# A change to a kernel

A Trainium2 kernel in Tile. Each change is traced through the code before it is run; then its result is given, and at the end why.

## The inputs

From the reference program:

~~~python
D_MODEL = 2048
BATCH = 1
SEQ = 256
DEPTH = 1
MIX_WIDTH = D_MODEL // 2
N_BRANCHES = 3
EPS = 1e-6
CHUNK = 128
GM_WIDTH = MIX_WIDTH
GM_GROUP_CH = 128
GM_GROUPS = GM_WIDTH // GM_GROUP_CH
S5_WIDTH = MIX_WIDTH
S5_GROUP_CH = 16
S5_GROUPS = S5_WIDTH // S5_GROUP_CH
S5_STATE = 64
DT_MIN = 1e-3
DT_MAX = 1e-1
SB_WIDTH = MIX_WIDTH
SB_HEAD_DIM = 128
SB_HEADS = SB_WIDTH // SB_HEAD_DIM
SB_BLOCK = 128
PROJ_COLS = 2 * GM_WIDTH + S5_WIDTH + 3 * SB_WIDTH + N_BRANCHES * D_MODEL
D_FF = 4 * D_MODEL
CHUNK_2 = 64
D_A = 768
K_A = 31
POOL_WINDOWS = (2, 4, 8, 16)
N_POOL_GROUPS = 4
POOL_GROUP = 128
D_B = N_POOL_GROUPS * POOL_GROUP
D_C = 768
K_C = 3
D_IN = 2 * D_A + D_B + 3 * D_C
N_BRANCH = 3
D_FF_2 = 4 * D_MODEL
_first_inputs = second_inputs
_narrow_inputs = second_inputs
_drawn_inputs = setup_inputs
def setup_inputs(seed=0):
    out = dict(first_inputs(seed))
    for name, value in second_inputs(seed + 1).items():
        if name != "x":
            out[name + "_2"] = value
    return out
def setup_inputs(seed=0):
    import zlib
    import numpy as np
    out = dict(_drawn_inputs(seed))
    spreads = {}
    factors = {'gm_norm_g': 3.339,
     's5_lambda_re': 64.0,
     's5_lambda_im': 30.184,
     's5_log_dt': 30.168,
     's5_b_re': 42.136,
     's5_b_im': 42.216,
     's5_c_re': 41.984,
     's5_c_im': 41.72,
     's5_b_glu': 29.852}
    for name, (base, spread) in spreads.items():
        noise = np.random.default_rng([zlib.crc32(name.encode()), seed]).standard_normal(out[name].shape)
        drawn = base * np.exp(spread * noise) if base else spread * noise
        out[name] = __import__('jax').numpy.asarray(drawn.astype(out[name].dtype))
    for name, factor in factors.items():
        out[name] = (out[name] * factor).astype(out[name].dtype)
    return out
~~~

## The kernel

This version passes the check below. Parts that the changes do not touch are left out, as marked.

~~~python
import math
from contextlib import ExitStack
import numpy as np
import concourse.bass as bass
import concourse.tile as tile
from concourse import mybir
from concourse._compat import with_exitstack
F32 = mybir.dt.float32
F32R = mybir.dt.float32r
I32 = mybir.dt.int32
AF = mybir.ActivationFunctionType
ALU = mybir.AluOpType
PSUM = bass.MemoryType.PSUM
P = 128
# ... lines 15 to 25 stand in the diff
    ("s5_d", 8), ("b_glu", 8), ("g2", 16), ("gf", 16), ("gmix", 16), ("b_gate2", 48),
    ("b_glu2", 12), ("wdwa", 186), ("bdwa", 6), ("lng", 6), ("lnb", 6), ("pscale", 4),
    ("wdwc", 18), ("gmlp", 16), ("gfin", 16),
]
# ... lines 30 to 43 left out
def plan():
    units = []
    def full(arr, col, key, kt=KT, k0=0):
        s = [(arr, k0 + k, col, key) for k in range(kt)]
        for i in range(0, kt, SLOTS):
            units.append(s[i:i + SLOTS])
# ... lines 50 to 81 left out
    for f in range(2):
        for m in range(32):
            full("w_mlp_in", 32 * f + m, ("mi%d" % f, m))
        for m in range(16):
            full("w_mlp_out", m, ("mo%d" % f, m), 32, 32 * f)
    for j in range(6):
        full("w_in_2", 6 + j, ("zg", j))
        full("w_in_2", j, ("zv", j))
    for j in range(6):
        full("w_in_2", 22 + j, ("gc", j))
        full("w_in_2", 28 + j, ("xv", j))
# ... lines 93 to 111 stand in the diff
        for m in range(32):
            full("w_up_2", 32 * f + m, ("up%d" % f, m))
        for m in range(16):
# ... lines 115 to 126 stand in the diff
        self.names = 0
# ... lines 128 to 141 stand in the diff
        self.tt(out, a, b, ALU.add)
    def sub(self, out, a, b):
        self.tt(out, a, b, ALU.subtract)
    def ts(self, out, a, s1, op0, s2=None, op1=None):
        if op1 is None:
# ... lines 147 to 156 stand in the diff
        self.nc.scalar.copy(out, in_)
    def mm(self, out, lhsT, rhs, start=True, stop=True):
        self.nc.tensor.matmul(out, lhsT, rhs, start=start, stop=stop)
    def tp(self, out, in_):
        self.nc.tensor.transpose(out, in_, self.C("ident"))
    def V(self, name, i=0, w=1):
        o = VOFF[name] + i
        return self.vec[:, o:o + w]
    def C(self, name):
        o = COFF[name]
        return self.cst[:, o:o + dict(CST)[name]]
    def b1(self, nm="b1"):
        return self.pb1.tile([P, T], F32, tag="b1", name=self.nm(nm), bufs=self.nb1)
# ... lines 170 to 173 left out
    def give(self, what, n=1):
        self.free[what] += n
    def bps(self):
        yield from self.take("bg")
        return self.pps.tile([P, 512], F32, tag="bg", name=self.nm("bg"), bufs=4)
# ... lines 179 to 181 left out
    def to_hl(self, v, which="hl", scale=None):
        t = self.hl(which)
        hi, lo = t[:, 0:T], t[:, T:2 * T]
        if scale is None:
            self.cp(hi, v)
            self.sub(lo, v, hi.bitcast(F32))
        else:
            self.act(hi, v, AF.Copy, scale=scale)
            self.stt(lo, v, scale, hi.bitcast(F32), ALU.mult, ALU.subtract)
        return t
    def spawn(self, gen, last=False):
        self.bgs.append([gen, 0, last])
        self.bgs.sort(key=lambda e: e[2])
    def run_bg(self, credit, force=False):
# ... lines 196 to 208 left out
        return self.vcost - v0
    def need(self, d, k):
        i = 0
        while k not in d:
            if i == 0 and DEBUG:
                print("forced", k, "at unit", self.n)
            i += 1
            assert i < 2000, k
            self.run_bg(0, force=True)
        return d[k]
    def rstd(self, out, ps, n, give=True):
        v, t = self.b1("rv"), self.b1("rt")
        self.ts(v, ps, 1.0 / n, ALU.mult, EPS, ALU.add)
        if give:
            self.give("bg")
        yield 1
        self.act(t, v, AF.Sqrt)
        yield 1
        self.nc.vector.reciprocal(out, t)
        self.vcost += 400
        for _ in range(2):
            self.mul(t, out, out)
            yield 0
            self.stt(t, t, -0.5, v, ALU.mult, ALU.mult)
            yield 0
            self.stt(out, t, 1.5, out, ALU.add, ALU.mult)
            yield 0
    def colsum(self, src):
        ps = yield from self.bps()
        self.mm(ps[:, 0:T], self.C("ones"), src)
        return ps[:, 0:T]
    def ss_feed(self, key, v, first, scale=None):
        kw = {} if scale is None else {"scale": scale}
# ... lines 242 to 244 left out
        else:
            t = self.b1("sq")
            self.act(t, v, AF.Square, **kw)
            self.add(self.SS[key], self.SS[key], t)
    def norm_gen(self, key, n=D):
        ps = yield from self.colsum(self.SS[key])
        yield 1
        r = self.b1("r")
        yield from self.rstd(r, ps, n)
        self.R[key] = r
# ... lines 255 to 261 stand in the diff
        if n >= len(self.units):
            return
        raw = self.raws[n // GRP][:, (n % GRP) * UW:(n % GRP + 1) * UW]
        hi = self.pw.tile([P, UW], F32R, tag="hi", name=self.nm("hi"), bufs=3)
        lo = self.pw.tile([P, UW], F32R, tag="lo", name=self.nm("lo"), bufs=3)
        self.cp(hi, raw)
        c = UW - self.pool_cols
        self.nc.vector.tensor_tensor(out=lo[:, 0:c], in0=raw[:, 0:c], in1=hi[:, 0:c].bitcast(F32), op=ALU.subtract)
        if c < UW:
            self.nc.gpsimd.tensor_tensor(out=lo[:, c:], in0=raw[:, c:], in1=hi[:, c:].bitcast(F32), op=ALU.subtract)
        self.split_ns = 70 + 1.04 * c
        self.w[n] = (hi, lo)
    def matmuls(self, n):
        hi, lo = self.w.pop(n)
        for s, (_, k, _, key) in enumerate(self.units[n]):
            if key not in self.ps:
                self.ps[key] = [self.pps.tile([P, T], F32, tag="mm", name=self.nm("mm"), bufs=4,
# ... lines 279 to 283 left out
            xh, xl = x[:, 0:T], x[:, T:2 * T]
# ... lines 285 to 291 left out
    def rhs(self, key, k):
# ... lines 293 to 301 left out
        if g == "glu":
            return self.need(self.g5h, k)
        if g in ("wo", "o2"):
            return self.mg[k]
        if g[:2] in ("mi", "up"):
            return self.h2[k]
        if g[:2] in ("mo", "dn"):
            return self.ff[k % 32]
        if g in ("zg", "zv", "gc", "xv", "gb", "zb", "gg0", "gg1", "gg2"):
            return self.h3[k]
        return self.need({"ao": self.za, "bo": self.zb, "co": self.zc}[g], k)
    def evac(self, key, ps):
        g, m = key
        getattr(self, "ev_" + g.rstrip("0123456789") if g not in ("s5", "o2") else "ev_" + g)(g, m, ps)
    def scaled(self, ps, r, nm):
        t = self.b1(nm)
# ... lines 318 to 326 stand in the diff
    def ev_v(self, g, m, ps):
        self.ev_q(g, m, ps)
        self.spawn(self.attention(m))
    def ev_gv(self, g, m, ps):
        self.gv[m] = self.scaled(ps, "x", "gv")
        if m == 7:
            self.spawn(self.gmlp())
    def ev_gu(self, g, m, ps):
        t = self.scaled(ps, "x", "gu")
        self.gu_raw[m] = t
# ... lines 337 to 343 left out
        self.sg[g[2], m] = t
    def ev_br(self, g, m, ps):
# ... lines 346 to 349 left out
        elif g == "br2":
            self.add(self.pm[m], self.pm[m], t)
            if m == 15:
                self.br_done = True
        else:
            if m == 0:
                self.phase2()
            p = self.pm.pop(m)
            self.add(t, t, p)
            self.mg[m] = self.to_hl(t, "hlb")
# ... lines 360 to 369 stand in the diff
        x = self.x1[m]
        self.add(x, x, ps)
        self.h2[m] = self.to_hl(x, "hl", self.V("g2", m))
        self.ss_feed("h2", x, m == 0)
        if m == 15:
            self.spawn(self.norm_gen("h2"))
    def ff_feed(self, r, m, ps):
        t = self.b1("ff")
        self.stt(t, ps, 0.0, self.need(self.R, r), ALU.max, ALU.mult)
# ... lines 379 to 382 left out
    def ev_mo(self, g, m, ps):
        x = self.x1[m]
        self.add(x, x, ps)
        if g == "mo1":
            self.h3[m] = self.to_hl(x, "hl", self.gfm[:, m:m + 1])
            self.ss_feed("n1", x, m == 0)
            self.ss_feed("n2", x, m == 0, self.V("gf", m))
            if m == 15:
                self.spawn(self.norm_mid())
    def norm_mid(self):
        p1 = yield from self.colsum(self.SS["n1"])
        p2 = yield from self.colsum(self.SS["n2"])
        yield 1
        ra, rb = self.b1("ra"), self.b1("rb")
        yield from self.rstd(ra, p1, D)
        t = self.b1("t")
        self.mul(t, ra, ra)
        self.mul(t, t, p2)
        self.give("bg")
        yield 0
        yield from self.rstd(rb, t, D, False)
        self.mul(rb, rb, ra)
        self.R["h3"] = rb
        yield 0
        for m in range(16):
            x = self.x1[m]
            self.stt(x, x, self.V("gf", m), ra, ALU.mult, ALU.mult)
            yield 0
        self.y_ready[0] = True
    def ev_zg(self, g, m, ps):
        t = self.scaled(ps, "h3", "zg")
        self.act(t, t, AF.Sigmoid, bias=self.V("b_glu2", 6 + m))
        self.sg["z", m] = t
    def ev_zv(self, g, m, ps):
        t = self.scaled(ps, "h3", "zv")
        u = self.pad("ua", 30)
        self.stt(u[:, 30:30 + T], t, self.V("b_glu2", m), self.sg.pop(("z", m)), ALU.add, ALU.mult)
        self.spawn(self.conv_a(m, u), True)
    def pad(self, nm, w):
        t = self.pc.tile([P, 30 + T], F32, tag="pad", name=self.nm(nm), bufs=8)
        self.nc.gpsimd.memset(t[:, 0:w], 0.0)
        return t
# ... lines 425 to 441 left out
        ps = yield from self.colsum(s)
# ... lines 443 to 453 left out
        ps = yield from self.colsum(self.SS["ln"])
# ... lines 455 to 467 left out
        self.sg[g, m] = self.scaled(ps, "h3", "gc")
# ... lines 469 to 489 left out
    def pool_b(self, j, u):
        w = POOL_W[j]
        cur, step = u, 1
        while step < w:
            nxt = self.pc.tile([P, 30 + T], F32, tag="pad", name=self.nm("pl"), bufs=8)
            lo = 2 * step - 1
            self.add(nxt[:, lo:16 + T], cur[:, lo:16 + T], cur[:, lo - step:16 + T - step])
            cur, step = nxt, 2 * step
# ... lines 498 to 500 left out
        t = self.b1("pl")
        self.stt(t, s, 1.0 / w, u[:, 16:16 + T], ALU.mult, ALU.subtract)
        yield 2
        ps = (yield from self.bps())[:, 0:T]
        self.mm(ps, self.wgrp[:, j, :], t)
        yield 1
        self.zb[j] = self.to_hl(ps, "hl", self.V("pscale", j))
        self.give("bg")
    def ev_gg(self, g, m, ps):
# ... lines 510 to 527 stand in the diff
        x = self.x1[m]
        self.add(x, x, ps)
        self.h2[m] = self.to_hl(x, "hl", self.V("gmlp", m))
        self.ss_feed("h4", x, m == 0)
        if m == 15:
            self.spawn(self.norm_gen("h4"))
    def ev_up(self, g, m, ps):
        self.ff_feed("h4", m, ps)
# ... lines 536 to 554 left out
    def attention(self, h):
# ... lines 556 to 564 left out
        def at(nm):
            return self.pa.tile([P, 384], F32, tag="at", name=self.nm(nm), bufs=6)
        z, l, lp = at("z"), at("l"), at("lp")
        vs = self.b1("vs")
# ... lines 569 to 591 left out
        self.mul(lp, lp, self.C("mask"))
        yield 2
        op = yield from self.bps()
        self.mm(op[:, 0:128], vs[:, 0:128], lp[:, 0:128])
        self.mm(op[:, 128:256], vs[:, 0:128], lp[:, 128:256], True, False)
        self.mm(op[:, 128:256], vs[:, 128:256], lp[:, 256:384], False, True)
        yield 1
        self.yc[h] = self.to_hl(op[:, 0:256])
# ... lines 600 to 607 stand in the diff
            self.act(self.gv[j], self.gv[j], AF.Gelu_apprx_tanh)
        yield 1
        for j in range(8):
            self.ss_feed("gm", self.gv[j], j == 0)
            yield 0
        self.mul(w, w, self.C("causal").unsqueeze(1).to_broadcast([P, 8, 128]))
        yield 1
        ps = yield from self.colsum(self.SS["gm"])
# ... lines 616 to 618 left out
        for j in range(8):
            v = self.gv[j]
            self.stt(v, v, self.V("gm_g", j), r, ALU.mult, ALU.mult)
            yield 0
        yield 1
        vs = [None] * 4
        for i in range(4):
            p = yield from self.bps()
            for a in range(4):
# ... lines 628 to 634 stand in the diff
            p = yield from self.bps()
            for a in range(4):
                j = 2 * i + a // 2
                self.mm(p[:, a * 128:(a + 1) * 128], vs[i][:, a * 128:(a + 1) * 128], w[:, j, :])
            yield 1
            for a in range(2):
                j = 2 * i + a
                t = self.gv.pop(j)
# ... lines 643 to 652 left out
    def vexp(self, out, x, t1, t2, ti):
        self.ts(t1, x, -87.0, ALU.max, 88.0, ALU.min)
        self.ts(t2, t1, 1.4426950408889634, ALU.mult, 12582912.0, ALU.add)
        self.ts(t2, t2, 12582912.0, ALU.subtract)
        self.stt(t1, t2, -0.693145751953125, t1, ALU.mult, ALU.add)
        self.stt(t1, t2, -1.42860682030941723212e-6, t1, ALU.mult, ALU.add)
        self.ts(t2, t2, 127.0, ALU.add, 8388608.0, ALU.mult)
        self.nc.vector.tensor_copy(ti, t2)
        c = [1.0 / math.factorial(i) for i in range(8)]
        self.ts(t2, t1, c[7], ALU.mult)
        for i in range(6, 0, -1):
            self.stt(t2, t2, c[i], t1, ALU.add, ALU.mult)
# ... lines 665 to 680 stand in the diff
        self.vexp(mag, th, t1, t2, sti)
        yield 0
        self.mul(th, lim, dt)
        self.ts(n, th, 1.0 / (2 * math.pi), ALU.mult, 12582912.0, ALU.add)
        self.ts(n, n, 12582912.0, ALU.subtract)
        c1 = 6.28125
        c2 = float(np.frombuffer((np.array([2 * math.pi - c1], np.float32).view(np.uint32)
                                  & np.uint32(0xFFFFF000)).tobytes(), np.float32)[0])
        c3 = 2 * math.pi - c1 - c2
        for cc in (c1, c2, c3):
# ... lines 691 to 705 left out
        AR, AI = self.AR, self.AI
# ... lines 707 to 716 left out
        self.nc.vector.reciprocal(q, t1)
        self.ts(n, are, 1.0, ALU.subtract)
        self.mul(t1, n, lre)
        self.mul(t2, aim, lim)
        self.add(t1, t1, t2)
        self.mul(self.K[:, 0, :], t1, q)
        yield 0
        self.mul(t1, aim, lre)
        self.mul(t2, n, lim)
# ... lines 726 to 837 stand in the diff
            self.run_bg(0, force=True)
        self.ctx_a.close()
        self.phlb = self.ctx.enter_context(self.tc.tile_pool(name="hlb", bufs=1))
        self.pc = self.ctx.enter_context(self.tc.tile_pool(name="pc", bufs=1))
        self.wgrp = self.pc.tile([P, 4, 128], F32, tag="wgrp", name="wgrp", bufs=1)
        self.nc.gpsimd.dma_start(out=self.wgrp, in_=self.wgrpd)
        self.gfm = self.pc.tile([P, 16], F32, tag="gfm", name="gfm", bufs=1)
        self.mul(self.gfm, self.V("gf", 0, 16), self.V("gmix", 0, 16))
    def start(self):
        nc = self.nc
        xs = self.pa.tile([P, 16, T], F32, tag="S", name="xs", bufs=1)
# ... lines 849 to 859 stand in the diff
            if i % 2 == 0:
# ... lines 861 to 867 stand in the diff
                nc.gpsimd.tensor_tensor(out=sq[i], in0=sq[i - 1], in1=sq[i], op=ALU.add)
        def gen():
            yield 1
            self.add(sq[3][:, 0:2], sq[3][:, 0:2], sq[3][:, 2:4])
            self.SS["x"] = self.b1("ss")
            self.add(self.SS["x"], sq[3][:, 0, :], sq[3][:, 1, :])
            yield from self.norm_gen("x")
        self.spawn(gen())
# ... lines 876 to 882 stand in the diff
        self.pb1 = ctx.enter_context(tc.tile_pool(name="b1", bufs=1))
        self.phl = ctx.enter_context(tc.tile_pool(name="hl", bufs=1))
# ... lines 885 to 890 stand in the diff
        self.R, self.SS = {}, {}
        self.free = {"bg": 4, "at": 6}
        self.total = {}
# ... lines 894 to 903 stand in the diff
        first = {}
        for i, u in enumerate(self.units):
# ... lines 906 to 916 stand in the diff
                    self.evac(key, ps)
                self.split(n + 2)
                if n + 4 < N:
                    k = self.units[n + 4][0][3]
                    if k[0] == "wo" and first[k] == n + 4:
                        self.prefetch_x(k[1])
                self.matmuls(n)
                credit = min(credit + UNIT_NS - self.split_ns - (self.vcost - v0), 3000.0)
                if credit > 0:
                    credit -= self.run_bg(credit)
            self.n = N
            for key, ps in self.pending:
                self.evac(key, ps)
            while self.bgs:
                self.n += 1
                self.run_bg(1e9)
@with_exitstack
def tile_kernel(ctx, tc, *aps):
    Body(ctx, tc, *aps).run()
def _pcol(a):
    return np.asarray(a).reshape(-1, P).T
def _layout(i):
    f = np.float32
    g = lambda n: np.asarray(i[n])
    W = {
# ... lines 942 to 947 left out
    units = plan()
    wts = np.empty((len(units) // GRP, P, GRP * UW), f)
    for n, u in enumerate(units):
        dst = wts[n // GRP]
        o = (n % GRP) * UW
        for s, (a, k, m, _) in enumerate(u):
            dst[:, o + s * P:o + (s + 1) * P] = W[a][k * P:(k + 1) * P, m * P:(m + 1) * P]
    xT = np.ascontiguousarray(g("x")[0].reshape(T, KT, P).transpose(2, 1, 0))
# ... lines 956 to 970 left out
    vec = np.concatenate([cols[n] for n, _ in VEC], axis=1)
    s = np.arange(P)
    upper = (s[:, None] < s[None, :]).astype(f)
    poolr = np.ones((4, 16), f)
    for j, w in enumerate(POOL_W):
        poolr[j] = w / np.minimum(np.arange(1, 17), w).astype(f)
    cc = {
        "ident": np.eye(P, dtype=f), "tri": upper.T, "ones": np.ones((P, P), f),
        "mask": np.concatenate([upper, np.ones((P, P), f), upper], axis=1),
        "causal": (s[:, None] <= s[None, :]).astype(f),
# ... lines 981 to 999 stand in the diff
def kernel(**inputs):
    import concourse.bacc as _bacc
    from concourse.bass_utils import run_bass_kernel_spmd as _run
    nc = _bacc.Bacc("TRN2", target_bir_lowering=False, num_devices=1)
    arrays, args = {}, []
    for name, a in _layout(inputs):
        a = np.ascontiguousarray(a)
        arrays["in_" + name] = a
        args.append(nc.dram_tensor("in_" + name, a.shape, mybir.dt.from_np(a.dtype), kind="ExternalInput").ap())
    args.append(nc.dram_tensor("out_0", (P, KT, T), F32, kind="ExternalOutput").ap())
# ... lines 1010 to 1014 left out
~~~

## The check

Each version is built for the chip and then run in the instruction-level simulator with its race detector on. The run must end, and the outputs must be finite and agree with the reference within bounds. A version can fail by a data race, a semaphore race, a deadlock, NaN or inf, wrong values, a read of memory that it has not written, or a refusal by the build. The simulator fills memory that was never written with NaN and refuses most reads of bytes that still belong to an earlier tile. Tile gives a tile its slot at its first write; tiles of one tag take their slots in the order in which the code first writes them, while other ready work may be reordered; a deadlock over slots is found when the kernel is built.

## Change 1, to the kernel above

~~~diff
--- before.py
+++ after.py
@@ -15,11 +15,11 @@
 T = 256
 D = 2048
 EPS = 1e-6
-DEBUG = False
+DEBUG = True
 KT = D // P
 SLOTS = 8
 UW = SLOTS * P
-GRP = 2
+GRP = 1
 UNIT_NS = SLOTS * 3 * 109
 VEC = [
     ("g1", 16), ("b_gate", 48), ("gm_g", 8), ("lre", 32), ("lim", 32), ("ldt", 32),
@@ -93,19 +93,24 @@
         full("w_in_2", 16 + j, ("gb", j))
     for j in range(4):
         full("w_in_2", 12 + j, ("zb", j))
-    def gate2(m):
-        for n in range(3):
-            full("w_gate_2", 16 * n + m, ("gg%d" % n, m))
-    gate2(0)
-    gate2(1)
+    flat = []
+    def more(arr, col, key, kt):
+        flat.extend((arr, k, col, key) for k in range(kt))
+    def gates2(m):
+        more("w_gate_2", 16 + m, ("gg1", m), KT)
+        more("w_gate_2", 32 + m, ("gg2", m), KT)
+    gates2(0)
     for m in range(16):
-        if m >= 1 and m + 1 < 16:
-            gate2(m + 1)
-        s = [("a_out", k, m, ("ao", m)) for k in range(6)]
-        s += [("b_out", k, m, ("bo", m)) for k in range(4)]
-        s += [("c_out", k, m, ("co", m)) for k in range(6)]
-        units.append(s[:8])
-        units.append(s[8:])
+        if m + 1 < 16:
+            gates2(m + 1)
+        more("b_out", m, ("bo", m), 4)
+        more("c_out", m, ("co", m), 6)
+    more("w_gate_2", 0, ("gg0", 0), KT)
+    for m in range(16):
+        if m + 1 < 16:
+            more("w_gate_2", m + 1, ("gg0", m + 1), KT)
+        more("a_out", m, ("ao", m), 6)
+    units += [flat[i:i + SLOTS] for i in range(0, len(flat), SLOTS)]
     for m in range(16):
         full("w_o_2", m, ("o2", m))
     for f in range(2):
@@ -115,12 +120,12 @@
             full("w_down_2", m, ("dn%d" % f, m), 32, 32 * f)
     return units
 class Body:
-    def __init__(self, ctx, tc, wts, xT, vec, cst, bmat, cmat, gmw, gmb, wgrp, out):
+    def __init__(self, ctx, tc, wts, xT, vec, cst, bcmp, bpad, cpad, gmw, gmb, wgrp, out):
         self.ctx, self.tc, self.nc = ctx, tc, tc.nc
         self.wts, self.xT, self.vecd, self.cstd = wts, xT, vec, cst
-        self.bmat, self.cmat, self.gmw, self.gmb, self.wgrpd, self.out = bmat, cmat, gmw, gmb, wgrp, out
+        self.bcmp, self.bpad, self.cpad, self.gmw, self.gmb, self.wgrpd, self.out = bcmp, bpad, cpad, gmw, gmb, wgrp, out
         self.units = plan()
-        self.vcost = 0.0
+        self.vcost, self.vlast = 0.0, None
         self.bgs = []
         self.n = 0
         self.pending = []
@@ -128,14 +133,17 @@
     def nm(self, s):
         self.names += 1
         return "%s_%d" % (s, self.names)
-    def vadd(self, ap, rate):
+    def vadd(self, out, rate, fixed, *ins):
         n = 1
-        for s in ap.shape[1:]:
-            n *= s
-        self.vcost += n * rate + 70
+        for d in out.shape[1:]:
+            n *= d
+        self.vcost += n * rate + fixed
+        if any(not isinstance(a, float) and a.tensor.name == self.vlast for a in ins):
+            self.vcost += 125
+        self.vlast = out.tensor.name
     def tt(self, out, a, b, op):
         self.nc.vector.tensor_tensor(out=out, in0=a, in1=b, op=op)
-        self.vadd(out, 1.04)
+        self.vadd(out, 1.04, 70, a, b)
     def mul(self, out, a, b):
         self.tt(out, a, b, ALU.mult)
     def add(self, out, a, b):
@@ -147,10 +155,10 @@
             self.nc.vector.tensor_scalar(out, a, s1, None, op0=op0)
         else:
             self.nc.vector.tensor_scalar(out, a, s1, s2, op0=op0, op1=op1)
-        self.vadd(out, 0.52)
+        self.vadd(out, 0.52, 130, a)
     def stt(self, out, a, s, b, op0, op1):
         self.nc.vector.scalar_tensor_tensor(out=out, in0=a, scalar=s, in1=b, op0=op0, op1=op1)
-        self.vadd(out, 1.04)
+        self.vadd(out, 1.04, 130, a, b)
     def act(self, out, in_, func, **kw):
         self.nc.scalar.activation(out=out, in_=in_, func=func, **kw)
     def cp(self, out, in_):
@@ -255,7 +263,7 @@
     def load(self, g):
         if g * GRP >= len(self.units):
             return
-        t = self.pw.tile([P, GRP * UW], F32, tag="raw", name=self.nm("raw"), bufs=3)
+        t = self.pw.tile([P, GRP * UW], F32, tag="raw", name=self.nm("raw"), bufs=4)
         self.nc.sync.dma_start(out=t, in_=self.wts[g])
         self.raws[g] = t
     def split(self, n):
@@ -318,9 +326,10 @@
         self.mul(t, ps, self.need(self.R, r))
         return t
     def ev_s5(self, g, m, ps):
-        self.u5[m] = self.scaled(ps, "x", "u5")
-        if m % 2 == 1:
-            self.s5_ready = m // 2 + 1
+        r = self.need(self.R, "x")
+        self.mul(self.u5[:, m].rearrange("p (i c) -> p c i", c=64), ps.rearrange("p (c i) -> p c i", i=4),
+                 r.rearrange("p (c i) -> p c i", i=4))
+        self.s5_ready = m + 1
     def ev_q(self, g, m, ps):
         self.qkv[g, m] = self.scaled(ps, "x", "q")
     ev_k = ev_q
@@ -360,10 +369,12 @@
     def ev_glu(self, g, m, ps):
         t = self.b1("glu")
         self.act(t, ps, AF.Sigmoid, bias=self.V("b_glu", m))
-        self.mul(t, t, self.u5[m])
-        self.yb[m] = self.to_hl(t)
+        y = self.b1("yb")
+        self.mul(y.rearrange("p (c i) -> p i c", i=4), t.rearrange("p (i c) -> p i c", c=64),
+                 self.u5[:, m].rearrange("p (i c) -> p i c", c=64))
+        self.yb[m] = self.to_hl(y)
     def prefetch_x(self, m):
-        t = self.b1("xl")
+        t = self.pc.tile([P, T], F32, tag="x1", name=self.nm("x1"), bufs=16)
         self.nc.gpsimd.dma_start(out=t, in_=self.xT[:, m, :])
         self.x1[m] = t
     def ev_wo(self, g, m, ps):
@@ -510,18 +521,18 @@
         t = self.scaled(ps, "h3", "gg")
         self.act(t, t, AF.Sigmoid, bias=self.V("b_gate2", 16 * int(g[2]) + m))
         self.sg[g[2], m] = t
+    def ev_bo(self, g, m, ps):
+        t = self.sg.pop(("1", m))
+        self.mul(t, t, ps)
+        self.pm[m] = t
+    def ev_co(self, g, m, ps):
+        t = self.sg.pop(("2", m))
+        self.mul(t, t, ps)
+        self.add(self.pm[m], self.pm[m], t)
     def ev_ao(self, g, m, ps):
         t = self.sg.pop(("0", m))
         self.mul(t, t, ps)
-        self.sg["t", m] = t
-    def ev_bo(self, g, m, ps):
-        t = self.sg.pop(("1", m))
-        self.mul(t, t, ps)
-        self.add(self.sg["t", m], self.sg["t", m], t)
-    def ev_co(self, g, m, ps):
-        t, a = self.sg.pop(("2", m)), self.sg.pop(("t", m))
-        self.mul(t, t, ps)
-        self.add(t, t, a)
+        self.add(t, t, self.pm.pop(m))
         self.mg[m] = self.to_hl(t, "hlb")
     def ev_o2(self, g, m, ps):
         self.need(self.y_ready, 0)
@@ -600,8 +611,10 @@
         self.give("bg")
         self.give("at", 3)
     def gmlp(self):
-        w = self.pa.tile([P, 8, 128], F32, tag="gmw", name="gmw", bufs=1)
-        b = self.pa.tile([P, 8, 128], F32, tag="gmb", name="gmb", bufs=1)
+        while not self.us_done:
+            yield 1
+        wb = self.pa.tile([P, 2, 8, 128], F32, tag="gu", name="gmw", bufs=1)
+        w, b = wb[:, 0], wb[:, 1]
         self.nc.gpsimd.dma_start(out=w, in_=self.gmw)
         self.nc.gpsimd.dma_start(out=b, in_=self.gmb.partition_broadcast(P))
         for j in range(8):
@@ -628,7 +641,7 @@
                 j, c = 2 * i + a // 2, a % 2
                 self.tp(p[:, a * 128:(a + 1) * 128], self.gv[j][:, c * 128:(c + 1) * 128])
             yield 1
-            vs[i] = self.pa.tile([P, 512], F32, tag="gms", name=self.nm("gms"), bufs=2)
+            vs[i] = self.pa.tile([P, 512], F32, tag="wt", name=self.nm("gms"), bufs=2)
             self.cp(vs[i], p)
             self.give("bg")
             yield 1
@@ -665,16 +678,13 @@
         self.stt(t2, t2, 1.0, ti.bitcast(F32), ALU.add, ALU.mult)
         self.stt(out, x, -87.0, t2, ALU.is_ge, ALU.mult)
     def s5_tables(self):
-        st = self.pa.tile([P, 20, 32], F32, tag="st", name="st", bufs=1)
+        st = self.pa.tile([P, 10, 32], F32, tag="st", name="st", bufs=1)
         sti = self.pa.tile([P, 32], I32, tag="sti", name="sti", bufs=1)
-        self.AR = self.pa.tile([P, 16, 32], F32, tag="AR", name="AR", bufs=1)
-        self.AI = self.pa.tile([P, 16, 2, 32], F32, tag="AI", name="AI", bufs=1)
+        self.AR = self.pa.tile([P, 11, 32], F32, tag="AR", name="AR", bufs=1)
+        self.AI = self.pa.tile([P, 11, 2, 32], F32, tag="AI", name="AI", bufs=1)
         self.K = self.pa.tile([P, 2, 32], F32, tag="K", name="K", bufs=1)
-        self.Cp = self.pa.tile([P, 2, 8, 32], F32, tag="Cp", name="Cp", bufs=1)
-        self.nc.gpsimd.memset(self.Cp, 0.0)
-        x = [st[:, i, :] for i in range(20)]
         lre, lim, ldt = self.V("lre", 0, 32), self.V("lim", 0, 32), self.V("ldt", 0, 32)
-        dt, mag, th, n, s, c, h2, q, t1, t2 = x[:10]
+        dt, mag, th, n, s, c, h2, q, t1, t2 = [st[:, i, :] for i in range(10)]
         self.vexp(dt, ldt, t1, t2, sti)
         yield 0
         self.mul(th, lre, dt)
@@ -726,112 +736,181 @@
         self.sub(t1, t1, t2)
         self.mul(self.K[:, 1, :], t1, q)
         yield 0
-        k = 1
-        while k < 16:
-            sh = [P, k, 32]
-            br = AR[:, k - 1:k, :].to_broadcast(sh)
-            bi = AI[:, k - 1:k, 1, :].to_broadcast(sh)
-            ar, ai = AR[:, 0:k, :], AI[:, 0:k, 1, :]
-            dr, dip, din = AR[:, k:2 * k, :], AI[:, k:2 * k, 1, :], AI[:, k:2 * k, 0, :]
+        for d, a, n, b in ((1, 0, 1, 0), (2, 0, 1, 1), (3, 1, 1, 1), (4, 3, 1, 3), (5, 3, 2, 4), (7, 3, 4, 6)):
+            sh = [P, n, 32]
+            br = AR[:, b:b + 1, :].to_broadcast(sh)
+            bi = AI[:, b:b + 1, 1, :].to_broadcast(sh)
+            ar, ai = AR[:, a:a + n, :], AI[:, a:a + n, 1, :]
+            dr, dip, din = AR[:, d:d + n, :], AI[:, d:d + n, 1, :], AI[:, d:d + n, 0, :]
             self.mul(dr, ar, br)
             self.mul(din, ai, bi)
+            self.mul(dip, ar, bi)
             self.sub(dr, dr, din)
-            yield 0
-            self.mul(dip, ar, bi)
             self.mul(din, ai, br)
+            yield 0
             self.add(dip, dip, din)
             self.ts(din, dip, -1.0, ALU.mult)
             yield 0
-            k *= 2
-        self.tables = True
     def s5(self):
         yield from self.s5_tables()
-        AR, AI = self.AR, self.AI
+        AR, AI, u5 = self.AR, self.AI, self.u5
+        kb = [self.pa.tile([P, 3, P], F32, tag="kb", name=self.nm("kb"), bufs=2) for _ in range(2)]
+        for t in kb:
+            self.nc.gpsimd.memset(t, 0.0)
+        def T(i):
+            return self.pa.tile([P, 512], F32, tag="T%d" % i, name=self.nm("T"), bufs=1)
+        E, US = None, None
+        def drive(i, W):
+            p = i % 2
+            ps = yield from self.bps()
+            for pl in range(2):
+                for ri in range(2):
+                    for e in range(2):
+                        for g in range(2):
+                            o = 256 * pl + 128 * ri + 64 * e
+                            w = (2 * pl + ri) * 128 + 64 * g
+                            self.mm(ps[64 * g:64 * g + 64, o:o + 64], W[64 * e:64 * e + 64, w:w + 64],
+                                    US[64 * e:64 * e + 64, 2 * i + pl, g, :])
+            return ps
+        for half in range(2):
+            ts = slice(16 * half, 16 * half + 16)
+            AB = self.pa.tile([P, 2, 16, 4, 16], F32, tag="AB", name=self.nm("AB"), bufs=1)
+            Bc = self.pa.tile([P, 2, 16, 16], F32, tag="Bc", name=self.nm("Bc"), bufs=1)
+            self.nc.gpsimd.dma_start(out=Bc, in_=self.bcmp[:, half])
+            yield 2
+            for ri in range(2):
+                self.cp(AB[:, ri, :, 0, :], Bc[:, ri])
+            sh = [P, 2, 16, 16]
+            for k in range(1, 4):
+                t = T(1).rearrange("p (r t h) -> p r t h", r=2, t=16)
+                x = Bc
+                self.mul(AB[:, :, :, k, :], x, AR[:, k - 1:k, ts].unsqueeze(3).to_broadcast(sh))
+                self.mul(t, x[:, ::-1], AI[:, k - 1, :, ts].unsqueeze(3).to_broadcast(sh))
+                self.add(AB[:, :, :, k, :], AB[:, :, :, k, :], t)
+                yield 0
+            if half == 0:
+                while self.s5_ready < 8:
+                    yield 1
+                yield 1
+                US = self.pa.tile([P, 16, 2, 64], F32, tag="gu", name="US", bufs=1)
+                for q in range(4):
+                    for g in range(2):
+                        for k in range(4):
+                            r = 64 * (q % 2) + 16 * k
+                            self.nc.sync.dma_start(
+                                out=US[r:r + 16, q // 2::2, g, :],
+                                in_=u5[32 * q + 16 * g:32 * q + 16 * g + 16, :, 64 * (3 - k):64 * (4 - k)])
+                E = self.pa.tile([P, 2, 32, 65], F32, tag="S", name="E", bufs=1)
+                self.nc.gpsimd.memset(E[:, :, :, 0:1], 0.0)
+                yield 2
+            prev = None
+            for j in range(5):
+                if j < 4:
+                    ps = yield from self.bps()
+                    for pl in range(2):
+                        for ri in range(2):
+                            o = (2 * pl + ri) * 128
+                            self.tp(ps[:, o:o + 128],
+                                    AB[:, ri, 4 * j + 2 * pl:4 * j + 2 * pl + 2].rearrange("p t k h -> p (t k h)"))
+                if prev is not None:
+                    pe = yield from drive(4 * half + j - 1, prev)
+                yield 1
+                if j < 4:
+                    W = self.pa.tile([P, 512], F32, tag="wt", name=self.nm("wt"), bufs=2)
+                    self.cp(W, ps)
+                    self.give("bg")
+                if prev is not None:
+                    for pl in range(2):
+                        i = 2 * (4 * half + j - 1) + pl
+                        self.cp(E[:, :, 2 * i:2 * i + 2, 1:65],
+                                pe[:, 256 * pl:256 * pl + 256].rearrange("p (r e c) -> p r e c", r=2, e=2))
+                    self.give("bg")
+                yield 1
+                prev = W
+        self.us_done = True
+        V = E[:, :, :, 1:65].rearrange("p r t (b j) -> p r t b j", j=8)
+        def step(dst, src, k, n):
+            shp = [P, 2, 32, n]
+            t1 = T(1)[:, 0:64 * n].rearrange("p (r t n) -> p r t n", r=2, t=32)
+            t2 = T(2)[:, 0:64 * n].rearrange("p (r t n) -> p r t n", r=2, t=32)
+            self.mul(t1, src, AR[:, k:k + 1, :].unsqueeze(3).to_broadcast(shp))
+            self.mul(t2, src[:, ::-1], AI[:, k].unsqueeze(3).to_broadcast(shp))
+            self.add(dst, dst, t1)
+            self.add(dst, dst, t2)
+        for j in range(1, 8):
+            step(V[:, :, :, :, j], V[:, :, :, :, j - 1], 3, 8)
+            yield 0
+        for b in range(1, 8):
+            step(V[:, :, :, b:b + 1, 7], V[:, :, :, b - 1:b, 7], 10, 1)
+            yield 0
+        for j in range(7):
+            step(V[:, :, :, 1:8, j], V[:, :, :, 0:7, 7], 3 + j, 7)
+            yield 0
         for qd in range(4):
-            B = self.pa.tile([P, 2, 2, 128], F32, tag="B", name=self.nm("B"), bufs=1)
-            Cr = self.pa.tile([P, 2, 8, 16], F32, tag="Cr", name=self.nm("Cr"), bufs=1)
-            self.nc.gpsimd.dma_start(out=B, in_=self.bmat[:, qd])
-            self.nc.gpsimd.dma_start(out=Cr, in_=self.cmat[:, qd])
-            S = self.pa.tile([P, 16, 2, 8, 16], F32, tag="S", name=self.nm("S"), bufs=1)
-            while self.s5_ready < qd + 1:
+            sl = slice(8 * qd, 8 * qd + 8)
+            C = self.pa.tile([P, 2, 8, 32], F32, tag="Cq", name=self.nm("Cq"), bufs=1)
+            B = self.pa.tile([P, 2, 8, 32], F32, tag="Bq", name=self.nm("Bq"), bufs=1)
+            self.nc.gpsimd.dma_start(out=C, in_=self.cpad[:, qd])
+            self.nc.gpsimd.dma_start(out=B, in_=self.bpad[:, qd])
+            CA = self.pa.tile([P, 4, 2, 8, 32], F32, tag="AB", name=self.nm("CA"), bufs=1)
+            yield 1
+            s1, s2 = [P, 8, 32], [P, 2, 8, 32]
+            kr = self.K[:, 0, sl].unsqueeze(2).to_broadcast(s1)
+            ki = self.K[:, 1, sl].unsqueeze(2).to_broadcast(s1)
+            t1 = T(1).rearrange("p (r t h) -> p r t h", r=2, t=8)
+            t2 = T(2).rearrange("p (r t h) -> p r t h", r=2, t=8)
+            self.mul(t1[:, 0], C[:, 0], kr)
+            self.mul(t1[:, 1], C[:, 1], ki)
+            self.mul(t2[:, 0], C[:, 0], ki)
+            self.mul(t2[:, 1], C[:, 1], kr)
+            yield 0
+            self.sub(CA[:, 0, 0], t1[:, 0], t1[:, 1])
+            self.stt(CA[:, 0, 1].rearrange("p t h -> p (t h)"), t2[:, 0].rearrange("p t h -> p (t h)"), -1.0,
+                     t2[:, 1].rearrange("p t h -> p (t h)"), ALU.mult, ALU.subtract)
+            yield 0
+            for k in range(1, 4):
+                t2 = T(2).rearrange("p (r t h) -> p r t h", r=2, t=8)
+                self.mul(CA[:, k], CA[:, 0], AR[:, k - 1:k, sl].unsqueeze(3).to_broadcast(s2))
+                self.mul(t2, CA[:, 0, ::-1], AI[:, k - 1, ::-1, sl].unsqueeze(3).to_broadcast(s2))
+                self.add(CA[:, k], CA[:, k], t2)
+                yield 0
+            yield 1
+            kp = yield from self.bps()
+            for bl in range(2):
+                for q in range(4):
+                    for ri in range(2):
+                        t = 4 * bl + q
+                        self.mm(kp[32 * q:32 * q + 32, 96 * bl:96 * bl + 96], B[:, ri, t, :],
+                                CA[:, 0:3, ri, t, :], ri == 0, ri == 1)
+            yield 1
+            for bl in range(2):
+                for q in range(4):
+                    pp = slice(32 * q, 32 * q + 32)
+                    self.cp(kb[bl][pp, :, pp], kp[pp, 96 * bl:96 * bl + 96].rearrange("p (k h) -> p k h", k=3))
+            self.give("bg")
+            yield 1
+            for bl in range(2):
+                m = 2 * qd + bl
+                ps = (yield from self.bps())[:, 0:256]
+                for k in range(3):
+                    self.mm(ps[:, 64 * k:192], kb[bl][:, k, :], u5[:, m, 0:64 * (3 - k)], k == 0, False)
+                for q in range(4):
+                    t = 4 * bl + q
+                    pp = slice(32 * q, 32 * q + 32)
+                    for i in range(4):
+                        for ri in range(2):
+                            g = E[:, ri, 8 * qd + t, 0:64] if i < 3 else E[:, ri, 8 * qd + t, 1:65]
+                            self.mm(ps[pp, 64 * i:64 * i + 64], CA[:, (i + 1) % 4, ri, t, :], g,
+                                    i == 3 and ri == 0, ri == 1)
                 yield 1
-            yield 2
-            for a in range(0, 8, 2):
-                pss = []
-                for tl in (a, a + 1):
-                    ps = yield from self.bps()
-                    bl, q = tl // 4, tl % 4
-                    for ri in range(2):
-                        self.mm(ps[:, ri * 256:(ri + 1) * 256], B[32 * q:32 * q + 32, ri, bl, :],
-                                self.u5[2 * qd + bl][32 * q:32 * q + 32, :])
-                    pss.append((tl, ps))
-                yield 1
-                for tl, ps in pss:
-                    for ri in range(2):
-                        self.cp(S[:, :, ri, tl, :],
-                                ps[:, ri * 256:(ri + 1) * 256].rearrange("p (c j) -> p j c", c=16))
-                    self.give("bg")
-            sl = slice(8 * qd, 8 * qd + 8)
-            def prod(S0, j, lo, n):
-                shp = [P, 2, 8, n]
-                t1 = self.pa.tile([P, 2, 8, 16], F32, tag="T1", name=self.nm("T1"), bufs=1)
-                t2 = self.pa.tile([P, 2, 8, 16], F32, tag="T2", name=self.nm("T2"), bufs=1)
-                src = S0[:, :, :, lo:lo + n]
-                a1 = AR[:, j:j + 1, sl].unsqueeze(3).to_broadcast(shp)
-                a2 = AI[:, j, :, sl].unsqueeze(3).to_broadcast(shp)
-                self.mul(t1[:, :, :, 0:n], src, a1)
-                self.mul(t2[:, :, :, 0:n], src[:, ::-1], a2)
-                return t1[:, :, :, 0:n], t2[:, :, :, 0:n]
-            for j in range(1, 16):
-                t1, t2 = prod(S[:, j - 1], 0, 0, 16)
-                self.add(S[:, j], S[:, j], t1)
-                self.add(S[:, j], S[:, j], t2)
-                yield 0
-            E = S[:, 15]
-            for c in range(1, 16):
-                t1, t2 = prod(E, 15, c - 1, 1)
-                self.add(E[:, :, :, c:c + 1], E[:, :, :, c:c + 1], t1)
-                self.add(E[:, :, :, c:c + 1], E[:, :, :, c:c + 1], t2)
-                if c % 2:
-                    yield 0
-            for j in range(15):
-                t1, t2 = prod(E, j, 0, 15)
-                self.add(S[:, j, :, :, 1:], S[:, j, :, :, 1:], t1)
-                self.add(S[:, j, :, :, 1:], S[:, j, :, :, 1:], t2)
-                yield 0
-            kr = self.K[:, 0, sl].unsqueeze(2).to_broadcast([P, 8, 16])
-            ki = self.K[:, 1, sl].unsqueeze(2).to_broadcast([P, 8, 16])
-            t1 = self.pa.tile([P, 2, 8, 16], F32, tag="T1", name=self.nm("T1"), bufs=1)
-            t2 = self.pa.tile([P, 2, 8, 16], F32, tag="T2", name=self.nm("T2"), bufs=1)
-            self.mul(t1[:, 0], Cr[:, 0], kr)
-            self.mul(t1[:, 1], Cr[:, 1], ki)
-            self.mul(t2[:, 0], Cr[:, 0], ki)
-            self.mul(t2[:, 1], Cr[:, 1], kr)
-            yield 0
-            for g in range(2):
-                pp, cc = slice(64 * g, 64 * g + 64), slice(16 * g, 16 * g + 16)
-                self.sub(self.Cp[pp, 0, :, cc], t1[pp, 0], t1[pp, 1])
-                self.stt(self.Cp[pp, 1, :, cc], t2[pp, 0], -1.0, t2[pp, 1], ALU.mult, ALU.subtract)
-            yield 2
-            for bl in range(2):
-                ps = (yield from self.bps())[:, 0:T]
-                for q in range(4):
-                    tl = 4 * bl + q
-                    for ri in range(2):
-                        self.mm(ps[32 * q:32 * q + 32, :], self.Cp[:, ri, tl, :],
-                                S[:, :, ri, tl, :].rearrange("p j c -> p c j"),
-                                ri == 0, ri == 1)
-                yield 1
-                u = self.u5[2 * qd + bl]
-                self.stt(u, u, self.V("s5_d", 2 * qd + bl), ps, ALU.mult, ALU.add)
+                self.stt(u5[:, m], u5[:, m], self.V("s5_d", m), ps, ALU.mult, ALU.add)
                 self.give("bg")
-                yield 0
         for m in range(8):
-            self.act(self.u5[m], self.u5[m], AF.Gelu_apprx_tanh)
+            self.act(u5[:, m], u5[:, m], AF.Gelu_apprx_tanh)
         while not self.br_done:
             yield 1
         for m in range(8):
-            self.g5h[m] = self.to_hl(self.u5[m])
+            self.g5h[m] = self.to_hl(u5[:, m])
             yield 0
     def phase2(self):
         while self.bgs:
@@ -849,11 +928,11 @@
         nc.scalar.dma_start(out=self.vec, in_=self.vecd)
         for i in range(4):
             nc.sync.dma_start(out=xs[:, 4 * i:4 * i + 4, :], in_=self.xT[:, 4 * i:4 * i + 4, :])
-            if i == 0:
-                self.load(0)
+            if i in (0, 2):
+                self.load(i // 2)
         nc.scalar.dma_start(out=self.cst, in_=self.cstd)
-        self.load(1)
-        self.load(2)
+        for i in range(2, 4):
+            self.load(i)
         sq = [None] * 4
         self.h1 = {}
         for i in range(4):
@@ -861,7 +940,7 @@
                 self.split(i // 2)
             for k in range(4 * i, 4 * i + 4):
                 self.h1[k] = self.to_hl(xs[:, k, :], "hl", self.V("g1", k))
-            sq[i] = self.pa.tile([P, 4, T], F32, tag=("gmw", "gmb")[i % 2], name=self.nm("sq"), bufs=1)
+            sq[i] = self.pa.tile([P, 4, T], F32, tag=("gu", "AB")[i % 2], name=self.nm("sq"), bufs=1)
             nc.gpsimd.tensor_tensor(out=sq[i], in0=xs[:, 4 * i:4 * i + 4, :], in1=xs[:, 4 * i:4 * i + 4, :],
                                     op=ALU.mult)
             if i > 0:
@@ -876,7 +955,7 @@
         self.spawn(self.s5(), True)
     def run(self):
         ctx, tc, nc = self.ctx, self.tc, self.nc
-        self.nb1, self.nhl = 32, 32
+        self.nb1, self.nhl = 25, 32
         self.pool_cols = 0
         cp = ctx.enter_context(tc.tile_pool(name="const", bufs=1))
         self.pw = ctx.enter_context(tc.tile_pool(name="w", bufs=1))
@@ -885,6 +964,7 @@
         self.pps = ctx.enter_context(tc.tile_pool(name="ps", bufs=1, space=PSUM))
         self.ctx_a = ExitStack()
         self.pa = self.ctx_a.enter_context(tc.tile_pool(name="pa", bufs=1))
+        self.u5 = self.pa.tile([P, 8, T], F32, tag="u5", name="u5", bufs=1)
         self.vec = cp.tile([P, VECW], F32, name="vec")
         self.cst = cp.tile([P, CSTW], F32, name="cst")
         self.raws, self.w, self.ps = {}, {}, {}
@@ -894,10 +974,11 @@
         for u in self.units:
             for s in u:
                 self.total[s[3]] = self.total.get(s[3], 0) + 1
-        for d in ("u5", "qkv", "gv", "gu", "gu_raw", "sg", "pm", "ya", "yb", "yc", "g5h", "mg", "x1", "h2",
+        for d in ("qkv", "gv", "gu", "gu_raw", "sg", "pm", "ya", "yb", "yc", "g5h", "mg", "x1", "h2",
                   "h3", "ff", "va", "za", "zb", "zc", "y_ready"):
             setattr(self, d, {})
         self.s5_ready = 0
+        self.us_done = False
         self.br_done = False
         self.split_ns = 1135
         N = len(self.units)
@@ -906,11 +987,13 @@
             first.setdefault(u[0][3], i)
         with tc.manual_schedule():
             self.start()
+            self.load(4)
+            self.load(5)
             credit = 0.0
             for n in range(N):
                 self.n = n
                 if n % GRP == 0:
-                    self.load(n // GRP + 3)
+                    self.load(n + 6)
                 v0 = self.vcost
                 pend, self.pending = self.pending, []
                 for key, ps in pend:
@@ -981,19 +1064,18 @@
         "poolr": np.broadcast_to(poolr.reshape(1, 64), (P, 64)),
     }
     cst = np.concatenate([cc[n] for n, _ in CST], axis=1)
-    bm = np.zeros((4, 2, 16, 4, 2, 2, 2, 64), f)
-    for ri, nme in enumerate(("s5_b_re", "s5_b_im")):
-        b = g(nme)[0].reshape(4, 2, 4, 2, 64, 16)
+    def pad(w):
+        o = np.zeros((2, 64, 4, 2, 8, 2, 16), f)
         for gg in range(2):
-            bm[:, gg, :, :, ri, :, gg, :] = b[:, :, :, gg].transpose(2, 4, 0, 1, 3)
-    bm = bm.reshape(P, 4, 2, 2, P)
-    cm = np.empty((2, 64, 4, 2, 8, 16), f)
-    for ri, nme in enumerate(("s5_c_re", "s5_c_im")):
-        c = g(nme)[0].reshape(4, 8, 2, 16, 64)
-        cm[:, :, :, ri] = c.transpose(2, 4, 0, 1, 3)
-    cm = cm.reshape(P, 4, 2, 8, 16)
+            o[gg, :, :, :, :, gg] = w[gg]
+        return o.reshape(P, 4, 2, 8, 32)
+    bs = np.stack([g("s5_b_re")[0], g("s5_b_im")[0]]).reshape(2, 32, 2, 64, 16).transpose(2, 3, 0, 1, 4)
+    cs = np.stack([g("s5_c_re")[0], g("s5_c_im")[0]]).reshape(2, 32, 2, 16, 64).transpose(2, 4, 0, 1, 3)
+    quarters = lambda w: w.reshape(2, 64, 2, 4, 8, 16).transpose(0, 1, 3, 2, 4, 5)
+    bcmp = bs.reshape(P, 2, 2, 16, 16).transpose(0, 2, 1, 3, 4)
+    bpad, cpad = pad(quarters(bs)), pad(quarters(cs))
     return [
-        ("wts", wts), ("xT", xT), ("vec", vec), ("cst", cst), ("bmat", bm), ("cmat", cm),
+        ("wts", wts), ("xT", xT), ("vec", vec), ("cst", cst), ("bcmp", bcmp), ("bpad", bpad), ("cpad", cpad),
         ("gmw", g("gm_w_s")[0].transpose(2, 0, 1)), ("gmb", g("gm_b_s")[0]),
         ("wgrp", g("w_pool_grp_2")[0].transpose(1, 0, 2)),
     ]
~~~

### Trace

1. Hunks in order.
- `DEBUG` True, `GRP` 2 to 1: one unit per raw tile.
- `plan`: the second phase's gates and `bo`/`co`, then `gg0`/`ao`, flattened into 8-slot units.
- `__init__`: `bcmp`, `bpad`, `cpad` replace `bmat`, `cmat`.
- `vadd`: cost only, reads `.tensor.name`.
- `load`: tag `raw` has 4 slots of 4 KiB.
- `ev_s5`, `ev_glu`: `u5` is one `[P,8,T]` tile with time in (i c) order.
- `prefetch_x`: pool `pc`, tag `x1`, 16 slots.
- `ev_bo/co/ao`: the sum goes through `pm`.
- `gmlp`: waits for `us_done`; tags `gu` and `wt`.
- `s5_tables`, `s5`: powers in 11 rows, drive through `US`, scan in `E`, output through `kb` and `CA`.
- `start`/`run`: loads 0..5 up front, then `load(n + 6)`; `sq` in `gu`/`AB`; `nb1` 25.
- `_layout`: new arrays.

2. Plan arithmetic. The first flat run has 32 + 15*42 + 10 = 672 entries, then 16 + 15*22 + 6 = 352; the total 1024 gives 128 full units. Each `bo m` comes after gates m, and `co m` after `bo m`, so `sg.pop` and `pm[m]` find their entries. `ao m` follows `gg0 m`. A unit touches about three keys, and pending evacuations are issued before `matmuls(n)`, so four `mm` banks hold.

3. Raw slots. After `start`, units 0 and 1 are split, so loads 4 and 5 take their slots; 2,3,4,5 are live. At n=0 `self.load(n + 6)` wants the slot of raw 2, whose readers come from `self.split(n + 2)` later in the same trip. Can that lock? The DMA sits on the sync queue, while split(2) runs on ScalarE and VectorE and needs only raw 2, already loaded. At n=50, load 56 waits for split(52) the same way. Later sync DMAs (`US`) queue behind, and the split does not need them. By the stated slot rule there is no cycle; a strictly textual treatment by `manual_schedule` would refuse it, and the printed lines do not show that. Some risk remains.

4. Powers. Rows: (1,0,1,0) A2, (2,..) A3, (3,1,1,1) A4, (4,3,1,3) A8, (5,3,2,4) A12 and A16, (7,3,4,6) A20..A32, ending at row 10. `step` uses row 3, row 10, then 3+j up to 9, which match A4, A32 and A4(j+1). `din` is reused only after `dr` has consumed it. Eleven rows suffice.

5. `US` and drive. q=3, g=1, k=2 writes partitions 96..111, index 1::2, from `u5` rows 112..127, columns 64..127, so time 4c+1. The 32 DMAs cover all partitions, both index parities and both g. `W` partition 64e+16k+h is the transposed (t k h), so it matches. `E` columns 1..64 of all 32 tiles are copied for j=1..4 in both halves, and column 0 is memset. No unwritten read.

6. PSUM in `drive`. `W[64 * e:64 * e + 64, ...]` with e=0 and e=1 uses row tiles 0 and 64, and both write `ps[64 * g:...]` in one bank. The page on PSUM in the Trainium skill states that two TensorE writes from different row tiles into one bank × quadrant raise a collision. The sequence e0g0, e0g1, e1g0, e1g1 puts e0g0 and e1g0 on quadrants 0 and 1. Each matmul is a whole group on its own 64 columns, so `has_written` does no harm, and queue order is all that separates them. On silicon this is a hazard; whether the simulator's detector treats two in-order TensorE writes as conflicting is not shown. It stays open as the main suspicion.

7. Output groups. The k=0 start covers columns 0..191; k=1 writes 64..191 and k=2 writes 128..191, accumulating. For q, i=0..2 add, then i=3, ri=0 starts on 192..255, clearing bits over quadrant q only, after its other columns are finished. The next q is another quadrant. This closes as correct. In `kp`, bl=1 starts after bl=0's groups have ended, so data stay.

8. Algebra. `CA` holds (re, -im); multiplying by the power needs (+ai, -ai), which `AI[:, k - 1, ::-1, sl]` gives. i=0..2 use CA 1..3 with the previous state, i=3 uses CA 0 with the state at 4c+3. `kb` off-diagonals are memset once, and only diagonals are rewritten. `ev_glu` restores (c i). `def T` shadows the constant, but `s5` writes 256 and 512 literally.

9. Shared tags. `sq[3]` in `AB` is read at `gen`'s first resume, before the long tables end. `gmlp` takes `gu` and `wt` only after `us_done`, set after the last `US` and `W` readers. `CA` takes `AB` after the last transpose. `kb` keeps both slots. `E` in tag `S` follows `xs`.

10. Space in phase 1, bytes: vec 2200, cst 3840, w 40960, b1 25600, hl 65536. In pa: u5 8192, at 9216, S 16640, gu 8192, AB 8192, wt 4096, Bc 2048, kb 3072, T 4096, Cq and Bq 4096, st and sti 1408, AR 1408, AI 2816, K 256, sum 73728. Total 211864 against about 208 KiB: about 1,000 free, unless left-out lines add tags. Phase 2 drops pa and is smaller.

11. `b1` slots. Eight `u5` and sixteen `x1` tiles left, seven slots were removed. The second phase holds up to 16 `pm` plus a few gates; the convolution's tiles stand in lines left out. Phase 1 has 25 against 24 left for the rest before, though `gmlp` now holds `gv` longer and `ev_glu` takes one extra tile. Unit order is left out, so no failure is shown.

12. Weighing. No certain fault appears. The riskiest new access is `drive`'s pair of row tiles in one bank, ordered only by the TensorE queue; next are the early `load(n + 6)` and the tight `b1` pool. The arithmetic and slot hand-over close, so a pass is expected, with a bank conflict as the likeliest alternative.

Verdict before the run: it passes the check (chance of passing: 57 in 100).

### Result

The version failed with a data race.

~~~text
PsumBankConflict: PSUM bank conflict (core 0): PE WRITE(bg_187_1480) and the earlier PE WRITE(bg_187_1480) both use PSUM bank 7, partitions 0-31, and nothing orders them: the earlier instruction is PE instruction #842 and engine PE is only synchronized with PE instructions through #781. PSUM collision: two Tensor Engine matmuls from different row tiles (stationary operands at SBUF partitions 0 and 64, tiling mode 64x64) write the same PSUM bank quadrant (partitions 0-63 and 0-63) without ordering. The PE array runs different row tiles of one tiling mode concurrently; on trn2 this is NRT error 1004 (PSUM_COLLISION) at 4 or more fp32 columns per matmul and silently wrong sums at 1-2 columns.
Prior Instruction I-1481 :  PE Matmult wait:S[Activation_49]>=65 out=[dt.float32@bg_187_1480_set:[[512, 64], [1, 64]]] in=[dt.float32@US_1287_set:[[2048, 64], [1, 64]], dt.float32@wt_182_1439_set:[[512, 64], [1, 64]]] start_tensor_calc=True stop_tensor_calc=True tile_size=(64, 64) tile_position=(0, 0) 
Current Instruction I-1483 :  PE Matmult wait:S[DMAHW2_49]>=112 out=[dt.float32@bg_187_1480_set+64:[[512, 64], [1, 64]]] in=[dt.float32@US_1287_set+131072:[[2048, 64], [1, 64]], dt.float32@wt_182_1439_set+32768:[[512, 64], [1, 64]]] start_tensor_calc=True stop_tensor_calc=True tile_size=(64, 64) tile_position=(64, 0) 
Current Instruction Traceback:
  File 
~~~

## Trying a fix

Step 6 found it: in `drive`, I-1481 at position (0, 0) and I-1483 at (64, 0) are `e` = 0 and 1 for `g` = 0, both in bank 7. Each `e` needs its own bank; evacuating one before taking the next keeps `s5` at two `bg` tiles.

~~~diff
--- before.py
+++ after.py
@@ -761,15 +761,13 @@
             return self.pa.tile([P, 512], F32, tag="T%d" % i, name=self.nm("T"), bufs=1)
         E, US = None, None
-        def drive(i, W):
-            p = i % 2
+        def drive(i, W, e):
             ps = yield from self.bps()
             for pl in range(2):
                 for ri in range(2):
-                    for e in range(2):
-                        for g in range(2):
-                            o = 256 * pl + 128 * ri + 64 * e
-                            w = (2 * pl + ri) * 128 + 64 * g
-                            self.mm(ps[64 * g:64 * g + 64, o:o + 64], W[64 * e:64 * e + 64, w:w + 64],
-                                    US[64 * e:64 * e + 64, 2 * i + pl, g, :])
+                    for g in range(2):
+                        o = 128 * pl + 64 * ri
+                        w = (2 * pl + ri) * 128 + 64 * g
+                        self.mm(ps[64 * g:64 * g + 64, o:o + 64], W[64 * e:64 * e + 64, w:w + 64],
+                                US[64 * e:64 * e + 64, 2 * i + pl, g, :])
             return ps
         for half in range(2):
@@ -813,17 +811,17 @@
                             self.tp(ps[:, o:o + 128],
                                     AB[:, ri, 4 * j + 2 * pl:4 * j + 2 * pl + 2].rearrange("p t k h -> p (t k h)"))
-                if prev is not None:
-                    pe = yield from drive(4 * half + j - 1, prev)
-                yield 1
-                if j < 4:
-                    W = self.pa.tile([P, 512], F32, tag="wt", name=self.nm("wt"), bufs=2)
-                    self.cp(W, ps)
-                    self.give("bg")
-                if prev is not None:
-                    for pl in range(2):
-                        i = 2 * (4 * half + j - 1) + pl
-                        self.cp(E[:, :, 2 * i:2 * i + 2, 1:65],
-                                pe[:, 256 * pl:256 * pl + 256].rearrange("p (r e c) -> p r e c", r=2, e=2))
-                    self.give("bg")
+                for e in range(2):
+                    if prev is not None:
+                        pe = yield from drive(4 * half + j - 1, prev, e)
+                    yield 1
+                    if e == 0 and j < 4:
+                        W = self.pa.tile([P, 512], F32, tag="wt", name=self.nm("wt"), bufs=2)
+                        self.cp(W, ps)
+                        self.give("bg")
+                    if prev is not None:
+                        i = 4 * (4 * half + j - 1)
+                        self.cp(E[:, :, i + e:i + 4:2, 1:65],
+                                pe[:, 0:256].rearrange("p (v r c) -> p r v c", v=2, r=2))
+                        self.give("bg")
                 yield 1
                 prev = W
~~~

Each `bg` tile of `drive` now receives one row tile only, and a reused bank waits for the copy into `E`. Columns (v r c) go to tiles 4I + 2v + e, where I is `drive`'s first argument, so all 32 tiles are still written once, and two `wt` slots still suffice. The extra yields delay `us_done` and with it `gmlp`, which presses on the 25 `b1` slots. A later fault may also have been hidden; the output matmuls use all 128 rows. Chance of passing: 73 in 100.

The patched version stopped with an error in the simulator.

~~~text
RuntimeError: I-4463: start=False matmul into bg_643_4457 outside an open accumulation group in that PSUM bank (none started, already stopped, or the data belongs to another group): missing start=True?
~~~

### A second try, on top of the first

The bank conflict is gone; another fault that it hid now shows, one that step 7 passed. As I-1481 was the first write to `bg_187_1480`, I-4458 is likely the first to `bg_643_4457`. Then I-4458 to I-4460 are the three `kb` matmuls, and I-4461 and I-4462 are q=0, i=0. I-4462 has `ri == 1` as its stop, so the group that k=0 opened over columns 0 to 191 ends there; I-4463, i=1 with start False, finds it stopped. The change's last flag sets the stop after every `i`. A repair can hold one group open until all its matmuls are issued, and stop it in all four quadrants. Running the columns from 192 first, and k=1 and k=2 last, lets k=2, which writes all 128 partitions, carry the only stop.

~~~diff
--- before.py
+++ after.py
@@ -891,14 +891,20 @@
                 m = 2 * qd + bl
                 ps = (yield from self.bps())[:, 0:256]
-                for k in range(3):
-                    self.mm(ps[:, 64 * k:192], kb[bl][:, k, :], u5[:, m, 0:64 * (3 - k)], k == 0, False)
                 for q in range(4):
                     t = 4 * bl + q
                     pp = slice(32 * q, 32 * q + 32)
-                    for i in range(4):
+                    for ri in range(2):
+                        self.mm(ps[pp, 192:256], CA[:, 0, ri, t, :], E[:, ri, 8 * qd + t, 1:65],
+                                ri == 0, ri == 1)
+                self.mm(ps[:, 0:192], kb[bl][:, 0, :], u5[:, m, 0:192], True, False)
+                for q in range(4):
+                    t = 4 * bl + q
+                    pp = slice(32 * q, 32 * q + 32)
+                    for i in range(3):
                         for ri in range(2):
-                            g = E[:, ri, 8 * qd + t, 0:64] if i < 3 else E[:, ri, 8 * qd + t, 1:65]
-                            self.mm(ps[pp, 64 * i:64 * i + 64], CA[:, (i + 1) % 4, ri, t, :], g,
-                                    i == 3 and ri == 0, ri == 1)
+                            self.mm(ps[pp, 64 * i:64 * i + 64], CA[:, i + 1, ri, t, :],
+                                    E[:, ri, 8 * qd + t, 0:64], False, False)
+                for k in range(1, 3):
+                    self.mm(ps[:, 64 * k:192], kb[bl][:, k, :], u5[:, m, 0:64 * (3 - k)], False, k == 2)
                 yield 1
                 self.stt(u5[:, m], u5[:, m], self.V("s5_d", m), ps, ALU.mult, ALU.add)
~~~

The columns from 192 finish as start-and-stop pairs per quadrant, the form that `kp` already ran. The k=0 matmul then clears written-bits, not data, over the bank and opens all four quadrants; 24 accumulations and k=1 follow, and k=2 stops. The products are unchanged in number, only reordered. The risk is that the stop covers columns 128 to 191 alone, although the message speaks of the bank. Wrong values later in `s5` or the second phase, never reached so far, remain possible. Chance of passing: 77 in 100.

The patched version passed the check.

The run confirms the two patches together; the second order was not tested alone, and the patched version was not run on a chip. The first cures the bank conflict: `drive` fills one row tile per `bg` tile. The second adds up the same products in another order, with one stop for the group, at k=2; it only quiets the simulator's group check. They give up issuing the two `e` halves together. Whether a stop quadrant by quadrant would also pass is not shown. No other printed place needs mending.

## Why change 1 failed

The deciding rule stands in the message and on the Trainium skill's PSUM page: different row tiles of one tiling mode may not write one bank × quadrant unsynchronised. Between two TensorE writes to one bank of one tile Tile supplies queue order only. Before the change each `tl` took its own `bps()` tile.

The second rule is the simulator's: a matmul issued as `mm` issues it here, with start False, needs an open group in that bank. The old output loop opened and stopped a group of two matmuls per `q`.

A chip would be harmed by the first fault: the skill page measured error 1004 at 4 or more fp32 columns, and these matmuls have 64. The second would not change its sums, since that page measured no effect of `last_mm`. This kernel was not run on a chip.

The trace in hindsight. Step 6 found the exact pair, (e0, g0) and (e1, g0), and cited the rule. It then said "whether the simulator's detector treats two in-order TensorE writes as conflicting is not shown" and left the matter open. Step 12 turned that into "No certain fault appears" and a pass, with a bank conflict as the likeliest alternative.

It was assumed that queue order might count as ordering. The rule is an exception to exactly that: row tiles run concurrently. The check runs a race detector and fails a data race, and no wait stands between the `mm` calls in the printed loop, so the fault could be read from the printed lines.

Step 7 followed the written-bits and the zero region, and there its result holds. It did not follow the stop flags, and so its "closes as correct" missed that the check refuses the group.

The counts in steps 2, 5 and 10 (1024 entries, 32 DMAs, 211864 bytes) recount correctly. The other risks named, `load(n + 6)` and 25 `b1` slots, stand unchanged in the patched version, which passed.

To carry over. When a matmul loop slices the stationary operand's partitions, list the row tile, bank and output quadrant of each call. Two row tiles of one tiling mode meeting in one bank × quadrant with no wait or explicit drain between them are a fault, whatever the columns and the queue order. Then list the start and stop flags in issue order: under this simulator's group check a matmul issued as `mm` does here, with start False, must find a group still open in that bank.
